# A change to a kernel

A Trainium2 kernel in Tile. Each change is traced through the code before it is run; then its result is given, and at the end why.

## The inputs

From the reference program:

~~~python
D_MODEL = 1024
BATCH = 1
SEQ = 512
DEPTH = 2
N_RET_HEADS = 4
RET_HEAD_DIM = 128
RET_WIDTH = N_RET_HEADS * RET_HEAD_DIM
POOL_WINDOWS = (2, 4, 8, 16)
POOL_GROUP_DIM = 128
POOL_WIDTH = len(POOL_WINDOWS) * POOL_GROUP_DIM
MIX_WIDTH = RET_WIDTH + POOL_WIDTH
IN_WIDTH = 4 * RET_WIDTH + POOL_WIDTH
CHUNK = 128
ROPE_BASE = 10000.0
CONV_WIDTH = 31
D_FF = -(-8 * D_MODEL // (3 * 256)) * 256
EPS = 1e-6
N_EVEN = (DEPTH + 1) // 2
N_ODD = DEPTH // 2
kernel_name = "retention_pool_conformer_hybrid"
_drawn_inputs = setup_inputs
def setup_inputs(seed: int = 0) -> dict:
    key = jax.random.key(seed)
    ks = jax.random.split(key, 24)
    f32 = jnp.float32
    def dense(k, shape, fan_in):
        return jax.random.normal(k, shape, f32) * (fan_in ** -0.5)
    def gain(k, shape):
        return 1.0 + 0.05 * jax.random.normal(k, shape, f32)
    def bias(k, shape):
        return 0.01 * jax.random.normal(k, shape, f32)
    return {
        "x": jax.random.normal(ks[0], (BATCH, SEQ, D_MODEL), f32),
        "positions": jnp.broadcast_to(jnp.arange(SEQ, dtype=jnp.int32), (BATCH, SEQ)),
        "mixer_norm_g": gain(ks[1], (DEPTH, D_MODEL)),
        "ffn_norm_g": gain(ks[2], (DEPTH, D_MODEL)),
        "final_norm_g": gain(ks[3], (D_MODEL,)),
        "ret_w_in": dense(ks[4], (N_EVEN, D_MODEL, IN_WIDTH), D_MODEL),
        "ret_norm_g": gain(ks[5], (N_EVEN, RET_WIDTH)),
        "pool_w": dense(ks[6], (N_EVEN, len(POOL_WINDOWS), POOL_GROUP_DIM, POOL_GROUP_DIM), POOL_GROUP_DIM),
        "pool_scale": gain(ks[7], (N_EVEN, POOL_WIDTH)),
        "mix_w_out": dense(ks[8], (N_EVEN, MIX_WIDTH, D_MODEL), MIX_WIDTH),
        "conv_w_pw1": dense(ks[9], (N_ODD, D_MODEL, 2 * D_MODEL), D_MODEL),
        "conv_b_pw1": bias(ks[10], (N_ODD, 2 * D_MODEL)),
        "conv_w_dw": dense(ks[11], (N_ODD, CONV_WIDTH, D_MODEL), CONV_WIDTH),
        "conv_b_dw": bias(ks[12], (N_ODD, D_MODEL)),
        "conv_ln_g": gain(ks[13], (N_ODD, D_MODEL)),
        "conv_ln_b": bias(ks[14], (N_ODD, D_MODEL)),
        "conv_w_pw2": dense(ks[15], (N_ODD, D_MODEL, D_MODEL), D_MODEL),
        "conv_b_pw2": bias(ks[16], (N_ODD, D_MODEL)),
        "ffn_w_gate": dense(ks[17], (DEPTH, D_MODEL, D_FF), D_MODEL),
        "ffn_w_up": dense(ks[18], (DEPTH, D_MODEL, D_FF), D_MODEL),
        "ffn_w_down": dense(ks[19], (DEPTH, D_FF, D_MODEL), D_FF),
    }
def setup_inputs(seed=0):
    import zlib
    import numpy as np
    out = dict(_drawn_inputs(seed))
    spreads = {}
    factors = {'ret_norm_g': 2.747,
     'conv_b_pw1': 8.0,
     'conv_b_dw': 6.593,
     'conv_ln_b': 22.095,
     'conv_b_pw2': 8.0,
     'pool_scale': 2.719,
     'conv_ln_g': 3.551}
    for name, (base, spread) in spreads.items():
        noise = np.random.default_rng([zlib.crc32(name.encode()), seed]).standard_normal(out[name].shape)
        drawn = base * np.exp(spread * noise) if base else spread * noise
        out[name] = __import__('jax').numpy.asarray(drawn.astype(out[name].dtype))
    for name, factor in factors.items():
        out[name] = (out[name] * factor).astype(out[name].dtype)
    return out
~~~

## The kernel

This version passes the check below. Parts that the changes do not touch are left out, as marked.

~~~python
import itertools
from contextlib import ExitStack
import numpy as np
import concourse.bass as bass
import concourse.tile as tile
from concourse import mybir
from concourse._compat import with_exitstack
F32 = mybir.dt.float32
F32R = mybir.dt.float32r
I32 = mybir.dt.int32
AF = mybir.ActivationFunctionType
ALU = mybir.AluOpType
PSUM = bass.MemoryType.PSUM
P = 128
D = 1024
S = 512
KT = D // P
NT = S // P
H = 4
DFF = 2816
FT = DFF // P
FH = FT // 2
NSTD = 4
GROUPS = [range(h + i, h + j) for h in (0, FH) for i, j in ((0, 3), (3, 7), (7, 11))]
CW = 31
EPS = 1e-6
CHUNK = 2048
AHEAD = 1
WARM = 10
FULL = slice(0, S)
NDVE = 2
HALVES = (slice(0, S // 2), slice(S // 2, S))
_VEC = {}
# ... lines 34 to 38 left out
NVEC = _at
_CON = {}
# ... lines 41 to 44 left out
NCON = _at
TWO_PI = 6.283185307179586476925286766559
S1 = 2048.0
MAGIC = 12582912.0
# ... lines 49 to 68 left out
def trunk(ctx: ExitStack, tc: tile.TileContext, a: dict):
    nc = tc.nc
    const = ctx.enter_context(tc.tile_pool(name="const", bufs=1))
    sm = ctx.enter_context(tc.tile_pool(name="sm", bufs=2))
    res = ctx.enter_context(tc.tile_pool(name="res", bufs=1))
    wp = ctx.enter_context(tc.tile_pool(name="wp", bufs=AHEAD + 1))
    xp = ctx.enter_context(tc.tile_pool(name="xp", bufs=1))
    wk = ctx.enter_context(tc.tile_pool(name="wk", bufs=2))
    pmm = ctx.enter_context(tc.tile_pool(name="pmm", bufs=3, space=PSUM))
    paux = ctx.enter_context(tc.tile_pool(name="paux", bufs=2, space=PSUM))
    vec = const.tile([P, NVEC], F32, name="vec")
    con = const.tile([P, NCON], F32, name="con")
    vg = const.tile([P, KT], F32, name="vg")
    def V(name, i=0, n=1):
        o, _ = _VEC[name]
        return vec[:, o + i:o + i + n]
    def C(name, i=0, n=None):
        o, w = _CON[name]
        return con[:, o + i:o + i + (w if n is None else n)]
    warm = sm.tile([P, 1], F32, tag="warm", name="warm", bufs=1)
    nc.vector.memset(warm, 0.0)
    nc.scalar.activation(warm, warm, AF.Identity)
    nc.sync.dma_start(vg, a["vec"][:, :KT])
    ident = C("ident")
    ones = C("ones")
    zero = wk.tile([P, S], mybir.dt.bfloat16, tag="act", name="zero")
    nc.vector.memset(zero, 0.0)
    idle = paux.tile([P, S], F32, tag="aux", name="ps_idle")
# ... lines 97 to 102 left out
    for layer in range(2):
        if layer:
            plan += [("w_pw1", i, 8, 256) for i in range(8)]
            plan += [("w_pw2", i, 4, 512) for i in range(2)] + [("w_pw2", i, 8, 256) for i in (2, 3)]
        plan += [(f"w_gu{layer}", i, 8, 256) for i in range(NSTD)]
    ready = {}
    state = {"started": 0, "next": 0, "used": 0}
    raws = {}
    halved = {("w_pw1", 6), ("w_pw1", 7), ("w_pw2", 0), ("w_pw2", 1)}
    def start_load():
        i = state["started"]
        if i >= len(plan):
            return
        state["started"] += 1
        name, j, kt, c = plan[i]
        raw = wp.tile([P, CHUNK], F32, tag="wr", name=f"wr{i}", bufs=AHEAD + 1)
        if i == 0:
            for k in range(KT):
                s = slice(k * c, (k + 1) * c)
                nc.sync.dma_start(X[:, k, :], xT[k])
                nc.sync.dma_start(raw[:, s], a[name][j][:, s])
            nc.sync.dma_start(con, a["con"])
        elif (name, c) == ("w_pw2", 512):
            for q in range(2):
                nc.sync.dma_start(raw.rearrange("p (k c) -> p k c", c=c)[:, :, 256 * q:256 * (q + 1)],
                                  a[name][q].rearrange("p (k c) -> p k c", c=256)[:, kt * j:kt * (j + 1), :])
        else:
            pieces = 4 if i == 1 else 1
            step = kt * c // pieces
            for k in range(pieces):
                s = slice(k * step, (k + 1) * step)
                nc.sync.dma_start(raw[:, s], a[name][j][:, s])
        raws[i] = raw
    BESIDE = (48, 16)
    def split_tiles(i, beside=False):
        t = wp.tile([P, P + 2 * CHUNK], F32R, tag=f"w{i % 2}", name=f"w{i}", bufs=1)
        at = [P + n * CHUNK - (BESIDE[n] if beside else 0) for n in range(2)]
        return [t[:, x:x + CHUNK] for x in at]
    def split_load(pieces=1, apart=False):
        i = state["next"]
        if i >= len(plan):
            return
        if i not in raws:
            start_load()
        state["next"] += 1
        name, j, kt, c = plan[i]
        n = kt * c
        raw = raws.pop(i)
        wh, wl = split_tiles(i, (name, j) in halved)
        ready[(name, j)] = (wh[:, :n].rearrange("p (k c) -> p k c", c=c),
                            wl[:, :n].rearrange("p (k c) -> p k c", c=c))
        pieces = KT if i == 0 else 4 if i == 1 else pieces
        step = n // pieces
        for k in range(pieces):
# ... lines 157 to 163 left out
            yield
    def chunk(name, j, ahead=AHEAD):
        i = state["used"]
        assert plan[i][:2] == (name, j), (plan[i], name, j)
        state["used"] += 1
        while state["next"] <= min(i + ahead, len(plan) - 1):
            for _ in split_load():
                pass
        return ready.pop((name, j))
    def mm3(out, wh, wl, xh, xl, start, stop):
        nc.tensor.matmul(out, lhsT=wh, rhs=xh, start=start, stop=False)
        nc.tensor.matmul(out, lhsT=wh, rhs=xl, start=False, stop=False)
        nc.tensor.matmul(out, lhsT=wl, rhs=xh, start=False, stop=stop)
    def feature_major(ps, wh, wl, xh, xl, cols=FULL, between={}, ks=range(KT)):
        for k in ks:
            if k in between:
                between[k]()
            for i in range(2):
                c = slice(i * P, (i + 1) * P)
                mm3(ps[:, i, cols], wh[:, k, c], wl[:, k, c], xh[k][:, cols], xl[k][:, cols], k == 0, k == KT - 1)
    def high_first(ps, wh, wl, xh, xl, cols, ks, k0=0):
        for low in range(2):
            for k in ks:
                for i in range(2):
                    c = slice(i * P, (i + 1) * P)
                    o = ps[:, i, cols]
                    if low:
                        nc.tensor.matmul(o, lhsT=wh[:, k - k0, c], rhs=xl[k][:, cols], start=False, stop=k == KT - 1)
                    else:
                        nc.tensor.matmul(o, lhsT=wh[:, k - k0, c], rhs=xh[k][:, cols], start=k == 0, stop=False)
                        nc.tensor.matmul(o, lhsT=wl[:, k - k0, c], rhs=xh[k][:, cols], start=False, stop=False)
    def split_scaled(h, l, src, scale):
        nc.scalar.activation(h, src, AF.Identity, scale=scale)
        nc.vector.scalar_tensor_tensor(l, src, scale, h.bitcast(F32), ALU.mult, ALU.subtract)
    def split(h, l, src):
        nc.scalar.copy(h, src)
        nc.vector.tensor_tensor(l, src, h.bitcast(F32), ALU.subtract)
    X = res.tile([P, KT, S], F32, name="X")
    xT = a["xT"].rearrange("(k p) s -> k p s", p=P)
    xin = None
    xgh = [None] * KT
    xgl = [None] * KT
    def norm_input(k, gain, acc, pool=None):
        pool = pool or xp
        xgh[k] = pool.tile([P, S], F32R, tag=f"xgh{k}", name=f"xgh{k}")
        xgl[k] = pool.tile([P, S], F32R, tag=f"xgl{k}", name=f"xgl{k}")
        split_scaled(xgh[k], xgl[k], X[:, k, :], gain)
        if acc is not None:
            square(k, acc)
    def square(k, acc):
        if k == 0:
            nc.scalar.activation(acc, X[:, 0, :], AF.Square)
        else:
            sq = wk.tile([P, S], F32, tag="sq", name=f"sq{k}")
            nc.scalar.activation(sq, X[:, k, :], AF.Square)
            nc.vector.tensor_tensor(acc, acc, sq, ALU.add)
    def rsqrt(hv, n, tag, pool=None):
        pool = pool or sm
        y = pool.tile([P, n], F32, tag=f"rs_y{tag}", name="rs_y")
        t = pool.tile([P, n], F32, tag=f"rs_t{tag}", name="rs_t")
        half = pool.tile([P, n], I32, tag=f"rs_i{tag}", name="rs_i")
        nc.vector.tensor_single_scalar(half, hv.bitcast(I32), 1, ALU.logical_shift_right)
        nc.vector.tensor_scalar(y.bitcast(I32), half, -1.0, float(0x5F3759DF - (1 << 22) - (1 << 31)), ALU.mult, ALU.add)
        for _ in range(3):
            nc.vector.tensor_tensor(t, y, y, ALU.mult)
            nc.vector.tensor_tensor(t, t, hv, ALU.mult)
            nc.vector.scalar_tensor_tensor(y, t, 1.5, y, ALU.subtract, ALU.mult)
        return y
    def token_sums(acc, cols=FULL):
        ps = paux.tile([P, S], F32, tag="aux", name="ps_ms")
        n = (cols.stop - cols.start) // P
        for t in range(n):
            at = cols.start + t * P
            nc.tensor.matmul(ps[:, t:t + 1], lhsT=acc[:, at:at + P], rhs=ones, start=True, stop=True)
        return ps[:, :n]
    def spread(v, name, out=None):
        n = v.shape[1]
        ps = paux.tile([P, S], F32, tag="aux", name=f"ps_{name}")
        for t in range(n):
            nc.tensor.matmul(ps[:, t * P:(t + 1) * P], lhsT=v[:, t:t + 1].to_broadcast([P, P]),
                             rhs=ident, start=True, stop=True)
        if out is None:
            out = wk.tile([P, n * P], F32, tag=f"bc_{name}", name=f"bc_{name}", bufs=1)
        nc.scalar.copy(out, ps[:, :n * P])
        return out
    def inv_rms(acc):
        v = sm.tile([P, NT], F32, tag="ms", name="ms")
        nc.vector.tensor_scalar(v, token_sums(acc), 0.5 / D, 0.5 * EPS, ALU.mult, ALU.add)
        return rsqrt(v, NT, "a4")
    def new_acc():
        return wk.tile([P, S], F32, tag="acc", name="acc", bufs=1)
    def pair(name):
        return pmm.tile([P, 2, S], F32, tag="mm", name=name)
    def add_residual(j, ps, gain=None, acc=None, bias=None, sign=ALU.add):
# ... lines 258 to 271 left out
    def both(ap):
        return ap.unsqueeze(1).to_broadcast([P, 2, S])
    def mixer():
        nonlocal xin
        with ExitStack() as m:
            mx = m.enter_context(tc.tile_pool(name="mx", bufs=1, reuse_waits="tile"))
# ... lines 278 to 280 left out
            HP, HS = P // 2, S // 2
            posi = mx.tile([P, HS], I32, tag="u", name="posi")
# ... lines 283 to 285 left out
            qk = [xp.tile([P, S], F32, tag=f"xgh{i}", name=f"qk{i}") for i in range(8)]
# ... lines 287 to 296 left out
            ang = mx.tile([P, HS], F32, tag="win", name="ang", bufs=2)
            kq = mx.tile([P, HS], F32, tag="win", name="kq", bufs=2)
            cosr = mx.tile([P, S], F32, name="cosr")
            sinr = mx.tile([P, S], F32, name="sinr")
# ... lines 301 to 318 left out
            for j in range(4):
# ... lines 320 to 322 left out
                for i in range(2):
                    q = qk[2 * j + i]
                    b = wk.tile([P, S], F32, tag="act", name="rot")
# ... lines 326 to 330 left out
            dec = mx.tile([P, H, S], F32, name="dec")
            nc.sync.dma_start(dec, a["dec"].rearrange("h p s -> p h s"))
            pw = wk.tile([P, 4, P], F32, tag="gu", name="pw")
            pwh = mx.tile([P, 4, P], F32R, name="pwh")
            pwl = mx.tile([P, 4, P], F32R, name="pwl")
# ... lines 336 to 339 left out
            for g in range(4):
                mh[4 + g] = mx.tile([P, S], F32R, name=f"mh{4 + g}")
                ml[4 + g] = mx.tile([P, S], F32R, name=f"ml{4 + g}")
            def pool_group(gi, ps):
                w = (2, 4, 8, 16)[gi]
                u = mx.tile([P, P + S], F32, tag="u", name="u")[:, :16 + S]
# ... lines 346 to 348 left out
                while d < w:
                    nxt = mx.tile([P, P + S], F32, tag="win", name="win", bufs=2)[:, :16 + S]
# ... lines 351 to 353 left out
                y = wk.tile([P, S], F32, tag="act", name="y")
# ... lines 355 to 357 left out
                yh = mx.tile([P, S], F32R, tag="yh", name="yh")
                yl = mx.tile([P, S], F32R, tag="yl", name="yl")
                split(yh, yl, y)
                po = paux.tile([P, S], F32, tag="aux", name=f"ps_p{gi}")
# ... lines 362 to 386 left out
            v = [xp.tile([P, S], F32, tag=f"xgl{t}", name=f"v{t}") for t in range(NT)]
            token_major("v", lambda t, ps: nc.vector.tensor_scalar_mul(v[t], ps, rtok[:, t:t + 1]))
            pos_ = [pair(f"ps_o{i}") for i in range(2)]
            for h in range(H):
                sT = []
                for j in range(NT):
                    n = S - j * P
                    ps = paux.tile([P, S], F32, tag="aux", name=f"ps_s{h}{j}")
                    nc.tensor.matmul(ps[:, :n], lhsT=qk[4 + h][:, j * P:(j + 1) * P], rhs=qk[h][:, j * P:],
                                     start=True, stop=True)
                    s = mx.tile([P, n], F32, tag=f"sT{j}", name=f"sT{h}{j}", bufs=2)
# ... lines 398 to 404 left out
            ret = [xp.tile([P, S], F32, tag=f"xgl{t}", name=f"ret{t}") for t in range(NT)]
            st = mx.tile([P, NT * H, 6], F32, name="st")
            ag = mx.tile([P, NT * H, 2], F32, name="ag")
# ... lines 408 to 416 left out
            var = mx.tile([P, NT * H], F32, name="var")
# ... lines 418 to 423 left out
            def gate(t, ps):
                sg = xp.tile([P, S], F32, tag=f"xgl{4 + t}", name=f"sg{t}")
                nc.scalar.activation(sg, ps, AF.Silu, scale=rtok[:, t:t + 1])
                nc.vector.tensor_tensor(ret[t], ret[t], sg, ALU.mult)
            token_major("g", gate)
            acc = new_acc()
            for j2 in range(2):
                ws = [chunk("w_o", 2 * j2 + jj) for jj in range(2)]
                pss = [pair(f"ps_wo{2 * j2 + jj}") for jj in range(2)]
                for ks in ((4, 5, 6, 7), (0, 1, 2, 3)):
                    for jj in range(2):
                        wh, wl = ws[jj]
                        for k in ks:
                            if mh[k] is None:
                                pt = paux.tile([P, S], F32, tag="aux", name=f"ps_t{k}")
                                for t in range(NT):
                                    nc.tensor.transpose(pt[:, t * P:(t + 1) * P], ret[t][:, k * P:(k + 1) * P], ident)
                                mh[k] = mx.tile([P, S], F32R, tag=f"xgh{k}", name=f"mh{k}")
                                ml[k] = mx.tile([P, S], F32R, tag=f"xgl{k}", name=f"ml{k}")
# ... lines 443 to 449 left out
    def ffn(layer, acc, gain):
        with tc.tile_pool(name=f"fx{layer}", bufs=1, reuse_waits="tile") as fx, \
                tc.tile_pool(name=f"fl{layer}", bufs=1, reuse_waits="tile") as fl, \
                tc.tile_pool(name=f"fh{layer}", bufs=1, reuse_waits="tile") as fh, \
                tc.tile_pool(name=f"fe{layer}", bufs=1, reuse_waits="tile") as fe, \
                tc.tile_pool(name=f"ff{layer}", bufs=1, reuse_waits="tile") as ff, \
                tc.manual_schedule(engines={mybir.EngineType.PE, mybir.EngineType.DVE, mybir.EngineType.Activation}):
            for pool, n in ((fe, P - BESIDE[0]), (ff, BESIDE[0] - BESIDE[1])):
                gap = pool.tile([P, n], F32, tag="gap", name=f"gap{layer}")
                nc.vector.memset(gap[:1, :1], 0.0)
            return ffn_in(layer, acc, gain, fx, fl, fh, fe, ff)
    def ffn_in(layer, acc, gain, fx, fl, fh, fe, ff):
        A, B = HALVES
        HS = S // 2
        Q = 4 * P
        row = {}
# ... lines 466 to 471 left out
        def load_gu(f):
            if NSTD <= f < FT:
                raw_g[f] = wp.tile([P, CHUNK], F32, tag="wr", name=f"wg{layer}_{f}", bufs=AHEAD + 1)
                nc.sync.dma_start(raw_g[f], a[f"w_gu{layer}"][f])
        def load_dn(s):
            if s >= len(steps):
                return
            n, j = steps[s]
            k = len(GROUPS[n]) * P
            half, at = GROUPS[n][0] // FH, GROUPS[n][0] % FH * P
            raw_d[s] = fx.tile([P, 2, 4 * P], F32, tag="dr", name=f"dr{layer}_{s}", bufs=2)
            for i in range(2):
                nc.sync.dma_start(raw_d[s][:, i, :k], a[f"w_dn{layer}"][8 * half + 2 * j + i][:, at:at + k])
        def block(t, half, r):
            return t.rearrange("p (h k r c) -> p h k r c", h=2, k=4, r=2)[:, half, :, r, :]
        def plain_parts(f):
            raw = raw_g[f].rearrange("p (k r c) -> p k r c", k=8, r=2)
            for at, k in ((slice(0, 8), slice(0, 2 * Q)), (slice(4, 8), slice(2 * Q, 3 * Q))):
                yield raw[:, at, 0 if k.start == 0 else 1, :], k
        def three(ap):
            return ap.rearrange("p (k c) -> p k c", c=P)
        def plain_hi(f):
            if f >= FT:
                return
            if f % 2 == NSTD % 2:
                t = [q.tile([P, 3 * Q], F32R, tag=g, name=f"{g}{layer}_{f}") for q, g in ((fe, "eh"), (ff, "el"))]
            else:
                t = [x[:, :3 * Q] for x in split_tiles(base + NSTD - 1, True)]
            plain[f] = t
            for raw, c in plain_parts(f):
                nc.scalar.copy(three(t[0][:, c]), raw)
        def plain_lo(f):
            if f < FT:
                h, l = plain[f]
                for raw, c in plain_parts(f):
                    nc.vector.tensor_tensor(three(l[:, c]), raw, three(h[:, c].bitcast(F32)), ALU.subtract)
        def add_up(f):
            if f < FT:
                a11, a21, a12, a22 = [block(raw_g[f], half, r) for half in range(2) for r in range(2)]
                for o, i in ((a22, a21), (a21, a11), (a11, a22), (a12, a11)):
                    nc.vector.tensor_tensor(o, o, i, ALU.add)
        SUMS = {1: (1, 1), 2: (0, 0), 3: (0, 1), 4: (1, 0)}
        def sums_hi(f, i):
            if f >= FT:
                return
            if f not in sums:
                sums[f] = split_tiles(base + NSTD, True)
            nc.scalar.copy(block(sums[f][0], *SUMS[i]), block(raw_g[f], *SUMS[i]))
        def sums_lo(f):
            if f < FT:
                h, l = sums[f]
                nc.vector.tensor_tensor(l, raw_g[f], h.bitcast(F32), ALU.subtract)
        def dn_tiles(s):
            if s in dn or s >= len(steps):
                return
            late = s >= FT - first and (s - FT + first) % 2 == 0
            if layer and s >= len(steps) - 2:
                dn[s] = split_tiles(base + s, True)
            elif late:
                dn[s] = [q.tile([P, 3 * Q], F32R, tag=g, name=f"{g}{layer}d{s}")[:, i:i + 2 * Q]
                         for q, g, i in zip((fe, ff), ("eh", "el"), BESIDE)]
            else:
                dn[s] = [fx.tile([P, 2 * Q], F32R, tag=g, name=f"{g}{layer}d{s}") for g in ("dh", "dl")]
        def dn_part(t, s):
            return t[:, :4 * 2 * P].rearrange("p (i c) -> p i c", i=2)[:, :, :len(GROUPS[steps[s][0]]) * P]
        def dn_hi(s, i):
            if s < len(steps):
                dn_tiles(s)
                nc.scalar.copy(dn_part(dn[s][0], s)[:, i, :], dn_part(raw_d[s].rearrange("p i c -> p (i c)"), s)[:, i, :])
        def dn_lo(s):
            if s < len(steps):
                h, l = [dn_part(x, s) for x in dn[s]]
                nc.vector.tensor_tensor(l, dn_part(raw_d[s].rearrange("p i c -> p (i c)"), s), h.bitcast(F32),
                                        ALU.subtract)
        def weights(s):
            for i in range(2):
                dn_hi(s, i)
            dn_lo(s)
            load_dn(s + 2)
        th, tl, t4 = [None] * 4, [None] * 4, []
        xg, xr = {}, {}
        def scaled(k):
            xg[k] = wk.tile([P, 4, HS], F32, tag="gu", name=f"xg{k}")
            for i in range(2):
                nc.scalar.activation(xg[k][:, 2 * i:2 * i + 2, :], X[:, k + 4 * i, :].rearrange("p (h t) -> p h t", h=2),
                                     AF.Identity, scale=V("ffn_g", 8 * layer + k + 4 * i))
        def combined(k):
            g, r = xg[k], fx.tile([P, 3, HS], F32, tag="xr", name=f"xr{k}")
# ... lines 560 to 563 left out
            if k % 2 == 0:
                t4.append(fx.tile([P, 2, HS], F32, tag="hl", name=f"t4_{k}", bufs=8))
            nc.vector.scalar_tensor_tensor(t4[k // 2][:, k % 2, :], r[:, 1, :], -1.0, b21, ALU.mult, ALU.subtract)
            th[k] = fh.tile([P, 3 * HS], F32R, tag=f"th{k}", name=f"th{layer}_{k}")
            tl[k] = fl.tile([P, 3 * HS], F32R, tag=f"tl{k}", name=f"tl{layer}_{k}")
            xr[k] = r.rearrange("p b t -> p (b t)")
            nc.scalar.copy(th[k], xr[k])
        def combined_lo(k):
            nc.vector.tensor_tensor(tl[k], xr[k], th[k].bitcast(F32), ALU.subtract)
        def last_operand():
            for k in range(4):
                split(xgh[k][:, B], xgl[k][:, B], t4[k // 2][:, k % 2, :])
        def product(out, w, xs, first):
            h, l = w
            for k in range(4):
                xh, xl = xs(k)
                for n, (u, v) in enumerate(((h, xh), (h, xl), (l, xh))):
                    nc.tensor.matmul(out, lhsT=u[:, k, :], rhs=v, start=first and k == 0 and n == 0,
                                     stop=k == 3 and n == 2, skip_group_check=True)
        def plain_of(f, i):
            return [three(x)[:, 4 * i:4 * i + 4, :] for x in plain[f]]
        def sum_of(f, i):
            return [block(x, *SUMS[i]) for x in sums[f]]
        def whole(k0, cols):
            return lambda k: (xgh[k0 + k][:, cols], xgl[k0 + k][:, cols])
        def part(i):
            s = slice(i * HS, (i + 1) * HS)
            return lambda k: (th[k][:, s], tl[k][:, s])
        def store_hidden(f, s, t, sign=None):
            if sign is None:
                nc.vector.tensor_tensor(s, s, t, ALU.mult)
            else:
                nc.vector.scalar_tensor_tensor(s, s, sign, t, ALU.mult, ALU.mult)
            hh[f] = fx.tile([P, S], F32R, tag="hh", name=f"hh{f}", bufs=8)
            hl[f] = fx.tile([P, S], F32R, tag="hl", name=f"hl{f}", bufs=8)
            nc.scalar.copy(hh[f], s)
            return lambda: nc.vector.tensor_tensor(hl[f], s, hh[f].bitcast(F32), ALU.subtract)
        def hidden(f, ps):
            t = wk.tile([P, 2, S], F32, tag="gu", name="gu")
            s = wk.tile([P, S], F32, tag="act", name="act")
            nc.vector.tensor_tensor(t, ps, both(row["rb"]), ALU.mult)
            nc.scalar.activation(s, t[:, 0, :], AF.Silu)
            yield
            rest = store_hidden(f, s, t[:, 1, :], -1.0)
            yield
            rest()
            yield
        def down(ps, s, i, ks, cols=FULL, out=None):
            n, j = steps[s]
            g = GROUPS[n]
            wh, wl = [dn_part(x, s)[:, i, :].rearrange("p (k c) -> p k c", c=P) for x in dn[s]]
            for k in ks:
                mm3(ps[:, i, cols] if out is None else out, wh[:, k, :], wl[:, k, :], hh[g[k]][:, cols],
                    hl[g[k]][:, cols], k == 0, k == len(g) - 1)
        def piece(s):
            ps = pair(f"ps_dn{s}")
            for i in range(2):
                down(ps, s, i, range(len(GROUPS[steps[s][0]])))
            return ps
        def add_piece(s, ps, *args):
            add_residual(steps[s][1], ps, *args, sign=ALU.subtract)
        def cycle(f, before):
            s = f - first
            x, y = [pair(f"ps_{n}{f}")[:, 0, :HS] for n in "xy"]
            z = paux.tile([P, S], F32, tag="aux", name=f"ps_z{f}")[:, :HS]
            sn = [wk.tile([P, 2, HS], F32, tag="sq", name=f"sn{i}") for i in range(2)]
            g = wk.tile([P, 2, S], F32, tag="gu", name="gu")
            sil = wk.tile([P, S], F32, tag="act", name="act")
# ... lines 632 to 670 left out
        ps = [pair("ps_gu0")]
# ... lines 672 to 729 left out
        before = lambda: add_piece(0, p0)
# ... lines 731 to 733 left out
        ps = piece(s0 - 1)
        before()
        weights(s0)
        before = lambda: add_piece(s0 - 1, ps)
# ... lines 738 to 753 left out
    def finish(s0, before, steps, acc, weights, piece, add_piece, down):
        A, B = HALVES
        HS = S // 2
        pts, stats = {}, {}
        def squared(k, cols):
            sq = wk.tile([P, cols.stop - cols.start], F32, tag="sq", name="sqf")
            nc.scalar.activation(sq, X[:, k, cols], AF.Square)
            return sq
        def add_squares(sq, cols):
            nc.vector.tensor_tensor(acc[:, cols], acc[:, cols], sq, ALU.add)
        def gains(ks, cols):
            for k in ks:
                nc.scalar.activation(X[:, k, cols], X[:, k, cols], AF.Identity, scale=V("fin_g", k))
        def half_piece(ps, s, i, cols):
            down(ps, s, i, range(4), cols, ps[:, i, :])
        def bank(ps):
            return ps.rearrange("p (i t) -> p i t", i=2)
        def tail_add(ps, s, cols, tiles=(0, 1)):
            j = 2 * steps[s][1]
            x = X[:, j + tiles[0]:j + tiles[-1] + 1, cols]
            nc.vector.tensor_tensor(x, x, ps[:, tiles[0]:tiles[-1] + 1, :], ALU.subtract)
        def turn(t, ks):
            if t not in pts:
                pts[t] = pair(f"ps_x{t}")
            for k in ks:
                nc.tensor.transpose(pts[t][:, k // 4, k % 4 * P:(k % 4 + 1) * P], X[:, k, t * P:(t + 1) * P], ident)
        def sums(cols, parts, first=True, last=True):
            if first:
                stats[cols.start] = paux.tile([P, S], F32, tag="aux", name="ps_fs")
            for t in range(2):
                for n, src in enumerate(parts):
                    nc.tensor.matmul(stats[cols.start][:, t:t + 1], lhsT=src[:, t * P:(t + 1) * P], rhs=ones,
                                     start=first and n == 0 and t == 0, stop=last and n == len(parts) - 1, skip_group_check=True)
        def row_rsqrt(cols):
            v = sm.tile([P, 2], F32, tag="ms2", name="ms")
            nc.vector.tensor_scalar(v, stats[cols.start][:, :2], 0.5 / D, 0.5 * EPS, ALU.mult, ALU.add)
            return rsqrt(v, 2, "a2")
        def scale_row(t, i, r, vector):
            o = wk.tile([P, S], F32, tag=("act", "gu")[vector], name="o")
            src, r = pts[t][:, i, :], r[:, t % 2:t % 2 + 1]
            if vector:
                nc.vector.tensor_scalar_mul(o, src, r)
            else:
                nc.scalar.mul(o, src, r)
            nc.sync.dma_start(a["out"][t * P:(t + 1) * P, i * S:(i + 1) * S], o)
        pss = [piece(s0)]
# ... lines 800 to 818 left out
        pc = bank(paux.tile([P, S], F32, tag="aux", name="ps_tc"))
# ... lines 820 to 822 left out
        sqa = [squared(k, A) for k in (6, 7)]
        pb = bank(pair("ps_tb")[:, 0, :])
        half_piece(pb, s0 + 2, 0, B)
        half_piece(pb, s0 + 2, 1, B)
        gains((2, 3), FULL)
        gains((4, 5, 6, 7), A)
        sums(A, [acc[:, A]] + sqa)
# ... lines 830 to 833 left out
        pd = [bank(paux.tile([P, S], F32, tag="aux", name=f"ps_td{i}")) for i in range(2)]
# ... lines 835 to 852 left out
        sums(B, [sq7], first=False)
# ... lines 854 to 861 left out
    def conv(acc):
        with ExitStack() as m:
            cx = m.enter_context(tc.tile_pool(name="cx", bufs=1, reuse_waits="tile"))
            cw = m.enter_context(tc.tile_pool(name="cw", bufs=2, reuse_waits="tile"))
            W = CW + S
            HS = S // 2
            d = cx.tile([P, KT, S], F32, name="d")
            zl = cx.tile([P, KT, S], F32R, name="zl")
            zh = cx.tile([P, KT, S], F32R, name="zh")
            dsum = new_acc()
            mus = cx.tile([P, S], F32, name="mus")
            lrs = cx.tile([P, S], F32, name="lrs")
            us, Rs, dgs = {}, {}, {}
            late = {4: zh, 5: zl}
            def gated(j, ps, cols, between=lambda: None):
                n = cols.stop - cols.start
                if j not in us:
                    us[j] = cw.tile([P, W], F32, tag="uv" if j < NDVE else "u", name=f"u{j}")
                    nc.vector.memset(us[j][:, :CW], 0.0)
                t = wk.tile([P, 2, n], F32, tag="gu", name="gu")
                s = wk.tile([P, n], F32, tag="act", name="act")
                nc.vector.tensor_tensor(t, ps[:, :, cols], rb[:, cols].unsqueeze(1).to_broadcast([P, 2, n]), ALU.mult)
                nc.scalar.activation(s, t[:, 1, :], AF.Sigmoid, bias=V("b_pw1", 8 + j))
                between()
                nc.vector.scalar_tensor_tensor(us[j][:, CW + cols.start:CW + cols.stop], t[:, 0, :], V("b_pw1", j), s,
                                               ALU.add, ALU.mult)
            def to_rows(j, cols):
                if j not in Rs:
                    Rs[j] = (cw.tile([P, 4, 28 + S], F32, tag="R", name=f"R{j}") if j not in late else
                             late[j].rearrange("p k t -> p (k t)")[:, :4 * (28 + S)].bitcast(F32)
                             .rearrange("p (i t) -> p i t", i=4))
                    dgs[j] = cw.tile([P, 4, 8, 32], F32, tag="dg", name=f"dg{j}")
                    nc.gpsimd.tensor_tensor(
                        dgs[j].rearrange("p i g c -> p (i g) c"),
                        V("dw", 32 * j, 32).unsqueeze(2).to_broadcast([P, 32, 32]),
                        C("mask32").unsqueeze(1).to_broadcast([P, 32, 32]), ALU.mult)
                lo, hi = cols.start + 28 if cols.start else 0, cols.stop + 28
                for q in range(4):
                    nc.sync.dma_start(Rs[j][32 * q:32 * q + 32, :, lo:hi],
                                      us[j][:, q + lo:q + hi])
            def conv_tile(j, cols, between={}):
                ps = paux.tile([P, S], F32, tag="aux", name=f"ps_c{j}")
                n = cols.stop - cols.start
                for g in range(8):
                    if g in between:
                        between[g]()
                    for i in range(4):
                        nc.tensor.matmul(ps[32 * i:32 * i + 32, :n], lhsT=dgs[j][:, i, g, :],
                                         rhs=Rs[j][:, i, 4 * g + cols.start:4 * g + cols.stop],
                                         start=g == 0, stop=g == 7, skip_group_check=True)
                return ps[:, :n]
            PV = (NDVE, NDVE + 1)
            s1 = dsum
            s2 = cx.tile([P, S], F32, name="s2")
            piv = mus
            def bias_tile(j, ps):
                nc.scalar.activation(d[:, j, :], ps, AF.Identity, bias=V("b_dw", j))
            def second_sums(j, cols, between=lambda: None):
                sq = s2 if j == PV[0] else wk.tile([P, cols.stop - cols.start], F32, tag="sq", name="sqc")
                nc.scalar.activation(sq, d[:, j, cols], AF.Square)
                between()
                if j != PV[0]:
                    nc.vector.tensor_tensor(s2[:, cols], s2[:, cols], sq, ALU.add)
            def pivot_tile(j, ps, cols):
                dj = d[:, j, cols]
                nc.vector.scalar_tensor_tensor(dj, ps, V("b_dw", j), piv[:, cols], ALU.add, ALU.subtract)
                nc.vector.tensor_tensor(s1[:, cols], s1[:, cols], dj, ALU.add)
                second_sums(j, cols)
            def two(ap):
                return ap.unsqueeze(1).to_broadcast([P, 2, HS])
            def stats(cols):
                p1, p2 = token_sums(s1, cols), token_sums(s2, cols)
                mean = sm.tile([P, 2], F32, tag="lm", name="mean", bufs=1)
                var = sm.tile([P, 2], F32, tag="lv", name="var", bufs=1)
                t = sm.tile([P, 2], F32, tag="lt", name="msq", bufs=1)
                nc.vector.tensor_scalar_mul(mean, p1, 1.0 / D)
                nc.vector.tensor_scalar(var, p2, 0.5 / D, 0.5 * EPS, ALU.mult, ALU.add)
                nc.vector.scalar_tensor_tensor(t, mean, 0.5, mean, ALU.mult, ALU.mult)
                nc.vector.tensor_tensor(var, var, t, ALU.subtract)
                return mean, rsqrt(var, 2, "a2")
            def centre(j, cols):
                dj = d[:, j:j + 2, cols]
                nc.vector.tensor_tensor(dj, dj, two(mus[:, cols]), ALU.subtract)
            def swish(j, cols):
                dj = d[:, j:j + 2, cols]
                nc.vector.tensor_tensor(dj, dj, two(lrs[:, cols]), ALU.mult)
                for i in (j, j + 1):
                    nc.scalar.activation(d[:, i, cols], d[:, i, cols], AF.Silu, scale=V("ln_g", i), bias=V("ln_b", i))
            def split_z(j, cols):
                dj = d[:, j:j + 2, cols]
                nc.scalar.copy(zh[:, j:j + 2, cols], dj)
                nc.vector.tensor_tensor(zl[:, j:j + 2, cols], dj, zh[:, j:j + 2, cols].bitcast(F32), ALU.subtract)
            row = {}
            def pivot_sum():
                nc.vector.tensor_tensor(dsum, d[:, PV[0], :], d[:, PV[1], :], ALU.add)
                row["sum"] = token_sums(dsum)
            def pivot_mean():
                row["piv"] = sm.tile([P, NT], F32, tag="lp", name="piv", bufs=1)
                nc.vector.tensor_scalar_mul(row["piv"], row["sum"], 1.0 / (2 * P))
            def into_sums(j, between=lambda: None):
                dj = d[:, j, :]
                nc.vector.tensor_tensor(dj, dj, piv, ALU.subtract)
                if j not in PV:
                    nc.vector.tensor_tensor(s1, s1, dj, ALU.add)
                second_sums(j, FULL, between)
            taps = iter([(j, q) for j in range(NDVE) for q in range(CW)])
            def some_taps(n):
                for j, q in itertools.islice(taps, n):
                    o, src = d[:, j, :], us[j][:, 1 + q:1 + q + S]
                    if q == 0:
                        nc.vector.tensor_scalar(o, src, V("dwc", CW * j), V("b_dw", j), ALU.mult, ALU.add)
                    else:
                        nc.vector.scalar_tensor_tensor(o, src, V("dwc", CW * j + q), o, ALU.mult, ALU.add)
            A, B = HALVES
            zhs = [zh[:, k, :] for k in range(KT)]
            zls = [zl[:, k, :] for k in range(KT)]
            def note(name, f, *args):
                row[name] = f(*args)
            def split_next(pieces=1):
                for _ in split_load(pieces):
                    pass
            def split_hi():
                load = split_load(1, True)
                next(load)
                return load
            def split_lo(load):
                for _ in load:
                    pass
                start_load()
            def one_tap():
                some_taps(1)
            def proj(j, between={}):
                pss[j] = pair(f"ps_pw{j}")
                feature_major(pss[j], *chunk("w_pw1", j, 0), xgh, xgl, between=between)
            def out_proj(w, j, cols):
                for i, q in enumerate((q0, q1)):
                    c = slice(2 * P * i, 2 * P * (i + 1))
                    high_first(q, w[0][:, :, c], w[1][:, :, c], zhs, zls, cols, range(j, j + 2), j // 4 * 4)
            pss = {}
            with tc.manual_schedule(engines={mybir.EngineType.PE, mybir.EngineType.DVE, mybir.EngineType.Activation,
                                             mybir.EngineType.SP}):
                start_load()
                split_next()
                start_load()
                start_load()
                proj(0, {5: lambda: note("r", inv_rms, acc)})
                hi = split_hi()
                proj(1, {1: lambda: note("rb", spread, row["r"], "rms")})
                rb = row["rb"]
                split_lo(hi)
                gated(0, pss[0], FULL)
                some_taps(7)
                hi = split_hi()
                proj(2)
                some_taps(1)
                gated(1, pss[1], FULL, one_tap)
                split_lo(hi)
                some_taps(8)
                hi = split_hi()
                proj(3)
                some_taps(1)
                gated(2, pss[2], FULL, one_tap)
                to_rows(2, FULL)
                split_lo(hi)
                some_taps(8)
                hi = split_hi()
                proj(4)
                some_taps(1)
                gated(3, pss[3], FULL, one_tap)
                to_rows(3, FULL)
                split_lo(hi)
                some_taps(8)
                hi = split_hi()
                c2 = conv_tile(2, FULL)
                some_taps(1)
                gated(4, pss[4], FULL, one_tap)
                split_lo(hi)
                to_rows(4, FULL)
                proj(5)
                bias_tile(2, c2)
                some_taps(14)
                hi = split_hi()
                c3 = conv_tile(3, FULL)
                some_taps(1)
                gated(5, pss[5], FULL, one_tap)
                split_lo(hi)
                some_taps(3)
                to_rows(5, FULL)
                bias_tile(3, c3)
                p6, p7 = [pair(f"ps_pw{j}") for j in (6, 7)]
                w6 = chunk("w_pw1", 6, 0)
                feature_major(p6, *w6, xgh, xgl, A, {4: lambda: (pivot_sum(), some_taps(2), pivot_mean(), some_taps(3)),
                                                     7: lambda: spread(row["piv"], "mu", piv)})
                nc.vector.scalar_tensor_tensor(s1, piv, -2.0, dsum, ALU.mult, ALU.add)
                c4 = conv_tile(4, FULL)
                gated(6, p6, A, one_tap)
                to_rows(6, A)
                for i in PV:
                    into_sums(i, one_tap)
                w7 = chunk("w_pw1", 7, 0)
                feature_major(p7, *w7, xgh, xgl, A)
                some_taps(NDVE * CW)
                into_sums(0)
                into_sums(1)
                pivot_tile(4, c4, FULL)
                c5 = conv_tile(5, FULL)
                gated(7, p7, A)
                to_rows(7, A)
                c6 = conv_tile(6, A)
                pivot_tile(5, c5, FULL)
                c7 = conv_tile(7, A)
                pivot_tile(6, c6, A)
                pivot_tile(7, c7, A)
                feature_major(p6, *w6, xgh, xgl, B, {2: lambda: note("A", stats, A),
                                                     5: lambda: spread(row["A"][0], "mu", mus[:, A])})
                gated(6, p6, B, lambda: centre(0, A))
                to_rows(6, B)
                hi = split_hi()
                feature_major(p7, *w7, xgh, xgl, B, {0: lambda: spread(row["A"][1], "lrs", lrs[:, A])})
                swish(0, A)
                centre(2, A)
                swish(2, A)
                split_lo(hi)
                split_z(0, A)
                centre(4, A)
                gated(7, p7, B, lambda: centre(6, A))
                to_rows(7, B)
                hi = split_hi()
                split_z(2, A)
                c6 = conv_tile(6, B)
                swish(4, A)
                split_lo(hi)
                pivot_tile(6, c6, B)
                swish(6, A)
                w0 = chunk("w_pw2", 0, 0)
                w1 = chunk("w_pw2", 1, 0)
                q0, q1 = [pair(f"ps_p2{j}") for j in range(2)]
                out_proj(w0, 0, A)
                split_z(4, A)
                c7 = conv_tile(7, B)
                split_z(6, A)
                out_proj(w0, 2, A)
                pivot_tile(7, c7, B)
                out_proj(w1, 4, A)
                note("B", stats, B)
                out_proj(w1, 6, A)
                spread(row["B"][0], "mu", mus[:, B])
                spread(row["B"][1], "lrs", lrs[:, B])
                centre(0, B)
                swish(0, B)
                centre(2, B)
                swish(2, B)
                centre(4, B)
                split_z(0, B)
                swish(4, B)
                centre(6, B)
                split_z(2, B)
                swish(6, B)
                split_z(4, B)
                split_z(6, B)
                for w, j in ((w0, 0), (w0, 2), (w1, 4), (w1, 6)):
                    out_proj(w, j, B)
                split_next(4)
            nacc = new_acc()
            for j in range(4):
                ps = (q0, q1)[j] if j < 2 else pair(f"ps_p2{j}")
                if j >= 2:
                    feature_major(ps, *chunk("w_pw2", j, 0 if j == 2 else AHEAD), zhs, zls)
                add_residual(j, ps, lambda k: V("ffn_g", 8 + k), nacc, bias=lambda k: V("b_pw2", k))
            return nacc
    acc = mixer()
    acc = ffn(0, acc, lambda k: V("mix_g", 8 + k))
    acc = conv(acc)
    acc = ffn(1, acc, None)
def _chunks(w, cols, kt=None):
    K, M = w.shape
    kt = K // P if kt is None else kt
    n = K // (kt * P)
    a = w.reshape(n, kt, P, M // cols, cols).transpose(0, 3, 2, 1, 4)
    return np.ascontiguousarray(a).reshape(n * (M // cols), P, kt * cols)
def _paired(a, b):
    K, M = a.shape
    return np.stack([a.reshape(K, M // P, P), b.reshape(K, M // P, P)], 2).reshape(K, 2 * M)
def _cols(v):
    return np.asarray(v).reshape(-1, P).T
def _constants():
# ... lines 1148 to 1155 left out
    con[:, _CON["invf"][0]] = np.tile(inv.astype(f), 2)
# ... lines 1157 to 1164 left out
def kernel(**inputs):
# ... lines 1166 to 1194 left out
    for name, v in ins.items():
        v = np.ascontiguousarray(v)
        arrays[f"in_{name}"] = v
        args[name] = nc.dram_tensor(f"in_{name}", v.shape, mybir.dt.from_np(v.dtype), kind="ExternalInput").ap()
    args["out"] = nc.dram_tensor("out_0", (S, D), F32, kind="ExternalOutput").ap()
# ... lines 1200 to 1204 left out
~~~

## The check

Each version is built for the chip and then run in the instruction-level simulator with its race detector on. The run must end, and the outputs must be finite and agree with the reference within bounds. A version can fail by a data race, a semaphore race, a deadlock, NaN or inf, wrong values, a read of memory that it has not written, or a refusal by the build. The simulator fills memory that was never written with NaN and refuses most reads of bytes that still belong to an earlier tile. Tile gives a tile its slot at its first write; tiles of one tag take their slots in the order in which the code first writes them, while other ready work may be reordered; a deadlock over slots is found when the kernel is built.

## Change 1, to the kernel above

~~~diff
--- before.py
+++ after.py
@@ -108,7 +108,7 @@
     ready = {}
     state = {"started": 0, "next": 0, "used": 0}
     raws = {}
-    halved = {("w_pw1", 6), ("w_pw1", 7), ("w_pw2", 0), ("w_pw2", 1)}
+    halved = {("w_pw2", 0), ("w_pw2", 1)}
     def start_load():
         i = state["started"]
         if i >= len(plan):
@@ -899,8 +899,8 @@
                 for q in range(4):
                     nc.sync.dma_start(Rs[j][32 * q:32 * q + 32, :, lo:hi],
                                       us[j][:, q + lo:q + hi])
-            def conv_tile(j, cols, between={}):
-                ps = paux.tile([P, S], F32, tag="aux", name=f"ps_c{j}")
+            def conv_tile(j, cols, between={}, ps=None):
+                ps = ps if ps is not None else paux.tile([P, S], F32, tag="aux", name=f"ps_c{j}")
                 n = cols.stop - cols.start
                 for g in range(8):
                     if g in between:
@@ -1048,65 +1048,59 @@
                 some_taps(3)
                 to_rows(5, FULL)
                 bias_tile(3, c3)
-                p6, p7 = [pair(f"ps_pw{j}") for j in (6, 7)]
-                w6 = chunk("w_pw1", 6, 0)
-                feature_major(p6, *w6, xgh, xgl, A, {4: lambda: (pivot_sum(), some_taps(2), pivot_mean(), some_taps(3)),
-                                                     7: lambda: spread(row["piv"], "mu", piv)})
+                proj(6, {4: lambda: (pivot_sum(), some_taps(2), pivot_mean(), some_taps(3)),
+                         7: lambda: spread(row["piv"], "mu", piv)})
+                hi = split_hi()
                 nc.vector.scalar_tensor_tensor(s1, piv, -2.0, dsum, ALU.mult, ALU.add)
                 c4 = conv_tile(4, FULL)
-                gated(6, p6, A, one_tap)
-                to_rows(6, A)
                 for i in PV:
                     into_sums(i, one_tap)
-                w7 = chunk("w_pw1", 7, 0)
-                feature_major(p7, *w7, xgh, xgl, A)
+                gated(6, pss[6], FULL, one_tap)
+                to_rows(6, FULL)
+                split_lo(hi)
+                proj(7)
                 some_taps(NDVE * CW)
                 into_sums(0)
                 into_sums(1)
                 pivot_tile(4, c4, FULL)
                 c5 = conv_tile(5, FULL)
-                gated(7, p7, A)
-                to_rows(7, A)
-                c6 = conv_tile(6, A)
+                gated(7, pss[7], FULL)
+                for cols in HALVES:
+                    to_rows(7, cols)
+                nc.scalar.activation(warm, warm, AF.Silu)
+                split_next()
+                p6, p7 = [pair(f"ps_c{j}") for j in (6, 7)]
+                c6 = conv_tile(6, A, ps=p6[:, 0, :])
                 pivot_tile(5, c5, FULL)
-                c7 = conv_tile(7, A)
+                c7 = conv_tile(7, A, ps=p7[:, 0, :])
                 pivot_tile(6, c6, A)
                 pivot_tile(7, c7, A)
-                feature_major(p6, *w6, xgh, xgl, B, {2: lambda: note("A", stats, A),
-                                                     5: lambda: spread(row["A"][0], "mu", mus[:, A])})
-                gated(6, p6, B, lambda: centre(0, A))
-                to_rows(6, B)
-                hi = split_hi()
-                feature_major(p7, *w7, xgh, xgl, B, {0: lambda: spread(row["A"][1], "lrs", lrs[:, A])})
+                c6 = conv_tile(6, B, ps=p6[:, 1, :], between={3: lambda: note("A", stats, A), 7: lambda: spread(row["A"][0], "mu", mus[:, A])})
+                centre(0, A)
+                c7 = conv_tile(7, B, ps=p7[:, 1, :], between={2: lambda: spread(row["A"][1], "lrs", lrs[:, A])})
                 swish(0, A)
                 centre(2, A)
                 swish(2, A)
-                split_lo(hi)
+                pivot_tile(6, c6, B)
                 split_z(0, A)
                 centre(4, A)
-                gated(7, p7, B, lambda: centre(6, A))
-                to_rows(7, B)
-                hi = split_hi()
+                swish(4, A)
                 split_z(2, A)
-                c6 = conv_tile(6, B)
-                swish(4, A)
-                split_lo(hi)
-                pivot_tile(6, c6, B)
-                swish(6, A)
+                pivot_tile(7, c7, B)
                 w0 = chunk("w_pw2", 0, 0)
                 w1 = chunk("w_pw2", 1, 0)
                 q0, q1 = [pair(f"ps_p2{j}") for j in range(2)]
                 out_proj(w0, 0, A)
+                out_proj(w0, 2, A)
+                centre(6, A)
+                swish(6, A)
                 split_z(4, A)
-                c7 = conv_tile(7, B)
-                split_z(6, A)
-                out_proj(w0, 2, A)
-                pivot_tile(7, c7, B)
+                note("B", stats, B)
                 out_proj(w1, 4, A)
-                note("B", stats, B)
-                out_proj(w1, 6, A)
                 spread(row["B"][0], "mu", mus[:, B])
                 spread(row["B"][1], "lrs", lrs[:, B])
+                split_z(6, A)
+                out_proj(w1, 6, A)
                 centre(0, B)
                 swish(0, B)
                 centre(2, B)
~~~

### Trace

1. Hunks in order.
   - `halved` loses `("w_pw1", 6)` and `("w_pw1", 7)`: offsets inside the `w{i % 2}` tiles change.
   - `conv_tile` gains `ps=None`, so it can write a given PSUM AP instead of a `paux` tile.
   - The manual block: `proj(6)` and `proj(7)` at full width. `split_hi`/`split_lo` move, and `split_next()` replaces the second pair. `gated` and `to_rows` for 6 and 7 are full width (row copy 7 in two parts). A Silu on `warm` is added. Two `pmm` pairs, `ps_c6` and `ps_c7`, hold conv tiles 6 and 7. Statistics run inside the B conv tiles. The A-side centre, swish, split and output projection are reordered.

2. Split tiles. The tile is `[P, P + 2 * CHUNK]` = 4224 words. Without `beside` the starts are 128 and 2176, and the second part ends at 2176+2048 = 4224, exactly the tile's end. `ready` holds views computed from the same starts, so readers and writers agree. In bounds.

3. Which chunk does each split reach? Part of `split_load` and the entry state are left out, but the printed order constrains them. `split_hi()` stands before `proj(1)` and its low half is written after it, so the block must run one chunk ahead: at `proj(1)` the high half being made is w_pw1 chunk 2.
   - On that count the splits before `proj(2)`, `proj(3)` and `proj(4)` take 3, 4 and 5. The one before `c2` takes 6, and the one before `c3` takes 7.
   - The new `split_hi()` after `proj(6)` therefore takes w_pw2 chunk 0. It shares its parity with w_pw1 chunk 6, whose readers have all been issued in `proj(6)`. The ACT copy waits for those matmuls, and they need nothing later from ACT.
   - `split_next()` after `proj(7)` takes w_pw2 chunk 1, in the parity of w_pw1 chunk 7.
   - `chunk("w_pw2", 0, 0)` and `chunk("w_pw2", 1, 0)` then find both ready, with the low halves issued earlier in the code.

4. Is a raw load lost, since `split_next()` prints no `start_load()`? After `split_lo(hi)` w_pw2 chunk 2 is loading into the raw slot chunk 0 left. The closing `split_next(4)` splits it. For chunk 3, `chunk("w_pw2", 3, AHEAD)` reaches `if i not in raws: start_load()`, then does the same for the first w_gu1 chunk. `started` and `next` end where the old code left them. If the unseen lines start a load themselves, that stands in for the removed one. The load only comes later.

5. `pmm` slots: three of two banks. Numbering from `pw0` = 0, `pw5` = 2, `pw6` = 0, `pw7` = 1, `ps_c6` = 2, `ps_c7` = 0, `q0` = 1, `q1` = 2, next pair = 0.
   - `ps_c6` needs `gated(5)` done and `ps_c7` needs `gated(6, pss[6], FULL, one_tap)`. Both are issued before.
   - `q0` needs `gated(7, pss[7], FULL)`, also earlier.
   - `q1` needs the last read of `ps_c6`, which is `pivot_tile(6, c6, B)` on DVE. It stands above `out_proj(w0, 0, A)`, and its producer, `conv_tile(6, B, ...)`, is earlier on PE.
   - The later `ps_p22` needs `pivot_tile(7, c7, B)`, also above. No cycle here.

6. `paux` slots: two. The order is now ms, mu, c4, c5, A sum 1, A sum 2, mu A, lrs A, B sum 1, B sum 2, mu B, lrs B. The first A sum takes c4's slot, freed by `pivot_tile(4, c4, FULL)`. The second takes c5's, freed by `pivot_tile(5, c5, FULL)`. Both are DVE instructions issued before the callback at g = 3. mu A waits for the `mean` op and lrs A for the `var` op, and neither DVE instruction needs a later matmul.

7. Can the callbacks inside `conv_tile(6, B)` block PE? At g = 3, `token_sums(s1, A)` needs `pivot_tile(7, c7, A)`, whose source is `conv_tile(7, A)`, finished in PE order before. At g = 7 the spread needs only the mean. In `conv_tile(7, B)` at g = 2 the spread needs `rsqrt`, issued on DVE under `note`. DVE meets `centre(0, A)` after all of `stats`, waiting only for the ACT copy into `mus`. These waits point backwards.

8. Accumulation bits and banks. `p6[:, 0, :]` and `p6[:, 1, :]` are 512 fp32 each, so one bank each. The A conv uses the first 256 columns of bank 0 and the B conv those of bank 1. The four `i` groups write quadrants 0 to 3, each with `start=g == 0`. The Trainium skill's PSUM page says a first matmul clears bits over its bank and the quadrants written, so a group does not disturb another quadrant. The sums issued mid-group go to `paux` banks. DVE reading A while PE writes B is on different banks. Slicing an AP again by partition is already done with `Rs[4]`.

9. Row copies. FULL for tile 6: `lo` = 0, `hi` = 540; at q = 3 the source ends at 543 = `W`. Tile 7: A is 0 to 284, B 284 to 540. `conv_tile(7, A)` at g = 0 reads 0:256, at g = 4 reads 16:272, at g = 7 reads 28:284. B at g = 7 reads 284:540. All written first, and both copies follow a full-width `gated(7)`.

10. Pool `cw`, two buffers. `dg6` replaces `dg4`, read by `c4`, issued before `to_rows(6, FULL)`. `dg7` replaces `dg5`, read by `c5`, issued before `to_rows(7, cols)`. `R6` and `R7` replace `R2` and `R3`, long consumed. `u6` and `u7` follow the copies of `u4` and `u5`. On SP, the load of w_pw2 chunk 2 waits for the low split of chunk 0, which DVE reaches after `gated(6)`, so `to_rows(7)` is not held for ever.

11. `piv = mus`: does the A mean spoil a pivot? `spread(row["A"][0], "mu", mus[:, A])` comes after every A pivot. `pivot_tile(6, c6, B)` and `pivot_tile(7, c7, B)` read `piv[:, B]`, rewritten only after `note("B", stats, B)`. The single-buffer `lm` and `lv` tiles for B wait for A's spreads, issued earlier.

12. A-side order. Pairs 0, 2, 4, 6 each get centre, swish, split. Pairs 0 and 2 are split before `out_proj(w0, 0, A)` and `out_proj(w0, 2, A)`; `split_z(4, A)` precedes `out_proj(w1, 4, A)`, and `split_z(6, A)` precedes `out_proj(w1, 6, A)`. `zh` and `zl` double as rows 4 and 5, whose reads by `c4` and `c5` come before any `split_z`.

13. Taps: 58 issued before `proj(6)`, plus 2 and 3 requested there, reaches all 62, so `d` tiles 0 and 1 are complete before `into_sums(0)`. Statistics B come after both B pivots, so all eight tiles are in `s1` and `s2`. `warm` was set to 0.0 and has its own tag and buffer; a Silu in place on it reaches no output.

14. Weighing. No step ended in a fault. The riskiest new access is `q1` taking the banks of `ps_c6` under a fixed PE order, closed by `pivot_tile(6, c6, B)` standing before `out_proj(w0, 0, A)`. The remaining doubt is the unseen part of `split_load`. The forecast is that the version ends with matching outputs.

Verdict before the run: it passes the check (chance of passing: 87 in 100).

### Result

The version passed the check.

## Why change 1 passed

A near version deadlocked:

~~~text
DeadlockException: Deadlock detected!
Tile wr30_6296 (needed by I-6297, InstDMACopy from kernel.py::134) is waiting for a slot of tag 'wr' of pool 'wp' (bufs=2); all of that tag's slots are held by wr28_5594, wr29_6291.
Tile w29_6293 (needed by I-6294, InstTensorCopy from kernel.py::158) is waiting for a slot of tag 'w1' of pool 'wp' (bufs=1); all of that tag's slots are held by w27_5712.
Tile ps_lrs_5870 (needed by I-5871, InstMatmult from kernel.py::243) is waiting for a slot of tag 'aux' of pool 'paux' (bufs=2); all of that tag's slots are held by ps_c6_5796, ps_c7_5861.
[cut]
~~~

From that version to this one:

~~~diff
--- before.py
+++ after.py
@@ -900,6 +900,6 @@
                     nc.sync.dma_start(Rs[j][32 * q:32 * q + 32, :, lo:hi],
                                       us[j][:, q + lo:q + hi])
-            def conv_tile(j, cols, between={}):
-                ps = paux.tile([P, S], F32, tag="aux", name=f"ps_c{j}")
+            def conv_tile(j, cols, between={}, ps=None):
+                ps = ps if ps is not None else paux.tile([P, S], F32, tag="aux", name=f"ps_c{j}")
                 n = cols.stop - cols.start
                 for g in range(8):
@@ -1070,12 +1070,13 @@
                 nc.scalar.activation(warm, warm, AF.Silu)
                 split_next()
-                c6 = conv_tile(6, A)
+                p6, p7 = [pair(f"ps_c{j}") for j in (6, 7)]
+                c6 = conv_tile(6, A, ps=p6[:, 0, :])
                 pivot_tile(5, c5, FULL)
-                c7 = conv_tile(7, A)
+                c7 = conv_tile(7, A, ps=p7[:, 0, :])
                 pivot_tile(6, c6, A)
                 pivot_tile(7, c7, A)
-                c6 = conv_tile(6, B, {3: lambda: note("A", stats, A), 7: lambda: spread(row["A"][0], "mu", mus[:, A])})
+                c6 = conv_tile(6, B, ps=p6[:, 1, :], between={3: lambda: note("A", stats, A), 7: lambda: spread(row["A"][0], "mu", mus[:, A])})
                 centre(0, A)
-                c7 = conv_tile(7, B, {2: lambda: spread(row["A"][1], "lrs", lrs[:, A])})
+                c7 = conv_tile(7, B, ps=p7[:, 1, :], between={2: lambda: spread(row["A"][1], "lrs", lrs[:, A])})
                 swish(0, A)
                 centre(2, A)
~~~

The place most likely to break is `paux`, with two slots under tag `aux`. During `conv_tile(6, B, ...)` and `conv_tile(7, B, ...)` the callbacks take four more: two `ps_ms`, `ps_mu` and `ps_lrs`. The lines that keep it right are `ps=p6[:, 1, :]` and `ps=p7[:, 1, :]`. The convolution outputs then sit in `pmm` pairs, so both `aux` slots rotate among sums and spreads only, each freed by an instruction that needs no later matmul.

In the near version both B outputs were `paux` tiles. The message says `ps_lrs_5870` waits with both slots held by `ps_c6_5796` and `ps_c7_5861`. `ps_c6` is freed by `pivot_tile(6, c6, B)`, which follows `swish(0, A)` on the hand-ordered DVE, and `swish` reads `lrs[:, A]`, which that spread writes. `ps_c7` cannot be freed either: its remaining matmuls come after the spread on PE. The waits on `wr30_6296` and `w29_6293` are likely downstream of this.

The deciding rule is from the code and the message: a tile keeps its slot until its last access, here its last reader, and the manual schedule fixes that reader's place. The `pmm` side closes because `pivot_tile(6, c6, B)` precedes `out_proj(w0, 0, A)`, and `q1` takes the slot of `ps_c6`.

The trace in hindsight. The forecast was right. Step 6 decided it: it lists the `aux` order with no tile for convolutions 6 and 7 after c5, and names what frees the slots that the four A-side sums and spreads take. Step 7 closes the waits inside the two B tiles. One detail of step 11 is false: the `lv` tile for B does not wait for a spread. `var` is last read by the DVE instructions of `rsqrt`, and the `lrs` spread reads the `rs_y` tile that `rsqrt` returns; only `lm` waits for a spread. Those DVE reads are also issued earlier, so the conclusion stands. Recounted and matching: 4224 words, row copies 0:540 and 284:540, 58 taps before `proj(6)` and 63 requested against 62, and the `pmm` rotation. Step 14 ranked `q1` above `paux` as the riskiest access, though the near version broke at `paux`. Steps 3 and 4 rested partly on left-out lines of `split_load`; the pass settles that neither the split order nor the dropped `start_load()` breaks this build in the simulator. A chip run is not run.

To carry over. When sums or broadcasts are moved inside an open accumulation under a manual schedule, count the PSUM slots of their tag while that output is live. Check that the reader freeing each slot does not stand behind an instruction needing the tile that waits.
